# A change to a kernel

A Trainium2 kernel in raw Bass. Each change is traced through the code before it is run; then its result is given, and at the end why.

## The inputs

From the reference program:

~~~python
D_MODEL = 1024
BATCH = 1
SEQ = 256
DEPTH = 1
N_MIXERS = 2
N_ATTN_LAYERS = (DEPTH + N_MIXERS - 1) // N_MIXERS
N_FOURIER_LAYERS = DEPTH // N_MIXERS
N_DIFF_HEADS = 8
DIFF_HEAD_DIM = D_MODEL // N_DIFF_HEADS // 2
DIFF_V_DIM = 2 * DIFF_HEAD_DIM
Q_BLOCK = 128
N_FOURIER_GROUPS = 4
FOURIER_GROUP_DIM = D_MODEL // N_FOURIER_GROUPS
N_EXPERT_GROUPS = 4
EXPERTS_PER_GROUP = 4
N_EXPERTS = N_EXPERT_GROUPS * EXPERTS_PER_GROUP
EXPERT_TOP_K = 2
D_EXPERT = D_MODEL // 2
N_ADA = 6
ADA_INIT_SCALE = 0.5
EPS = 1e-6
N_ATTN_HEADS = 8
ATTN_HEAD_DIM = 64
KV_LATENT = 256
N_IDX_HEADS = 8
IDX_HEAD_DIM = 32
TOPK_MAX = 256
N_RWKV_HEADS = 8
RWKV_HEAD_DIM = 64
DECAY_LORA = 64
AAA_LORA = 64
GATE_LORA = 160
N_GROUPS = 4
EXPERTS_PER_GROUP_2 = 8
N_EXPERTS_2 = N_GROUPS * EXPERTS_PER_GROUP_2
D_EXPERT_2 = 512
TOP_K_EXPERTS = 2
NORM_EPS = 1e-6
GN_EPS = 64e-5
ATTN_W = N_ATTN_HEADS * ATTN_HEAD_DIM
RWKV_W = N_RWKV_HEADS * RWKV_HEAD_DIM
IDX_Q_W = N_IDX_HEADS * IDX_HEAD_DIM
def setup_inputs(seed=0):
    out = dict(first_inputs(seed))
    for name, value in second_inputs(seed + 1).items():
        if name != "x":
            out[name + "_2"] = value
    return out
def setup_inputs(seed=0):
    import zlib
    import numpy as np
    out = dict(_drawn_inputs(seed))
    spreads = {}
    factors = {'norm_mix': 6.666,
     'norm_ffn': 4.158,
     'attn_lam_q1': 3.155,
     'attn_lam_k1': 102.712,
     'attn_lam_q2': 6.639,
     'attn_lam_k2': 8.0,
     'attn_subln': 4.716,
     'router_group_b': 8.0,
     'router_expert_b': 7.964,
     'mix_norm_g_2': 4.313,
     'kv_norm_g_2': 28.621,
     'q_norm_g_2': 30.375,
     'k_norm_g_2': 32.938,
     'rwkv_w2_2': 5.41,
     'rwkv_a0_2': 7.459,
     'rwkv_k_k_2': 200.0,
     'rwkv_k_a_2': 8.0,
     'rwkv_ln_w_2': 200.0,
     'rwkv_ln_b_2': 197.439,
     'moe_norm_g_2': 14.388,
     'router_expert_bias_2': 32.474,
     'rwkv_w0_2': 2.686}
    for name, (base, spread) in spreads.items():
        noise = np.random.default_rng([zlib.crc32(name.encode()), seed]).standard_normal(out[name].shape)
        drawn = base * np.exp(spread * noise) if base else spread * noise
        out[name] = __import__('jax').numpy.asarray(drawn.astype(out[name].dtype))
    for name, factor in factors.items():
        out[name] = (out[name] * factor).astype(out[name].dtype)
    return out
~~~

## The kernel

This version passes the check below. Parts that the changes do not touch are left out, as marked.

~~~python
import math
from contextlib import ExitStack
import numpy as np
import concourse.bass as bass
from concourse import mybir
F32 = mybir.dt.float32
I32 = mybir.dt.int32
ALU = mybir.AluOpType
ACT = mybir.ActivationFunctionType
X = mybir.AxisListType.X
P = 128
S = 256
D = 1024
NT = S // P
KC = D // P
# ... lines 16 to 32 left out
def build(nc, inp, out, debug=None, until=99):
    ctx = ExitStack()
    with ctx:
# ... lines 36 to 38 left out
        def sem(name):
            if name not in sems:
                sems[name] = nc.alloc_semaphore(name)
            return sems[name]
# ... lines 43 to 71 left out
        before = sb("before", P)
# ... lines 73 to 89 left out
        ps = [ctx.enter_context(nc.psum_tensor(f"ps{i}", [P, 512], F32)) for i in range(8)]
# ... lines 91 to 109 left out
        def colP(name):
            i = PERM_COLS.index(name)
            return colsP[:, i * KC:(i + 1) * KC]
        def load_perm(sp):
            vectors = (inp["norm_ffn"][0], inp["ada_b"][0, 3 * D:4 * D], inp["ada_b"][0, 4 * D:5 * D],
                       inp["moe_norm_g_2"][0], inp["ada_b_2"][0, 3 * D:4 * D], inp["ada_b_2"][0, 4 * D:5 * D])
            for i, src in enumerate(vectors):
# ... lines 117 to 191 left out
        def ada_columns(pe, vecs, bank, name, chunks=None, perm=False):
            for n, m in enumerate(vecs):
# ... lines 194 to 224 left out
        def rms_vector(v, n, out3, weight=None, name="xn_ready", perm=False):
# ... lines 226 to 230 left out
            for t in range(NT):
# ... lines 232 to 235 left out
                elif weight is None:
# ... lines 237 to 317 left out
        def start_sync(sp):
            for i, name in enumerate(("c", "c_2")):
# ... lines 320 to 335 left out
            for i, name in enumerate(("q_norm_g_2", "k_norm_g_2")):
# ... lines 337 to 345 left out
            for i, name in enumerate(("attn_lam_q1", "attn_lam_k1", "attn_lam_q2", "attn_lam_k2")):
# ... lines 347 to 438 left out
        if True:
            def attention_sync(sp):
# ... lines 441 to 447 left out
                for i, m in enumerate((2, 5)):
# ... lines 449 to 599 left out
            def attention_vector(v):
# ... lines 601 to 623 left out
                def first(u):
# ... lines 625 to 650 left out
                for h in range(H + 1):
# ... lines 652 to 658 left out
                    if h:
                        first(a)
                        fill(1)
                        first(b)
# ... lines 663 to 707 left out
        def output_tensor(pe):
            pe.wait_ge(sem("g_out"), 1)
            for n, step in enumerate(OT_STEPS):
# ... lines 711 to 723 left out
            for g in range(4):
# ... lines 725 to 727 left out
                for i, c in enumerate(OT_ORDER):
# ... lines 729 to 743 left out
        def output_scalar(act):
            for step in OT_STEPS:
                if step[0] in OT_SCALAR:
                    act.wait_ge(sem("oT_psum"), OT_STEPS.index(step) + 1)
# ... lines 748 to 753 left out
        def output_vector(v):
            norm_heads(v, 1, slice(H - 1, H))
            for step in OT_STEPS:
                if step[0] not in OT_SCALAR:
                    v.wait_ge(sem("oT_psum"), OT_STEPS.index(step) + 1)
# ... lines 759 to 1167 left out
        def experts(k, ne, sides=None, afterwards=None, ahead=True):
# ... lines 1169 to 1199 left out
            def load_weights(sp, e, j, pair, par):
                w = MOE[k][j][bass.ds(2 * pair + e, 1), :, :].rearrange("o (p c) n -> p (o c n)", p=P)
                sp.dma_start(flat(e, j, par), w).then_inc(loaded(e, j, par), 16)
            def load_spared(sp, pair, it, par):
                if not isinstance(it, int):
                    sp.wait_ge(sem("gate_used" + n), it - 1)
                for e in SPARE:
                    load_weights(sp, e, 0, pair, par)
            def load_rest(sp, pair, it, par):
                for j in range(3):
                    for e in range(2):
                        if j or e not in SPARE:
                            sp.wait_ge(sem(("gate_used", "up_used", "down_used")[j] + n), it)
                            load_weights(sp, e, j, pair, par)
# ... lines 1214 to 1451 left out
        LORA, GATE0 = 6, 7
# ... lines 1453 to 1457 left out
        def shifted_product(pe, m, halves=(0, 1)):
# ... lines 1459 to 1461 left out
            if o == 0 and 0 in halves:
                p2_ready(pe, i)
# ... lines 1464 to 1483 left out
        for i in range(GATE0 + 4):
            count[i % MIX_CELLS] += 4 if i == LORA else 1
            p2_loads[i] = 16 * count[i % MIX_CELLS]
        def p2_ready(pe, i):
            pe.wait_ge(sem(f"p2_loaded{i % MIX_CELLS}"), p2_loads[i])
# ... lines 1489 to 1505 left out
        with nc.Block() as block:
            @block.sync
            def _(sp):
                for i in range(4):
                    p2_load(sp, i, p2(i), w_cols(w_in, *pieces[i]))
                for i, (a, m) in enumerate(((g_b[0:1, 0, :], 2), (g_b[0:1, 1, :], 5), (xn_sb[0:1, 0:D], 3), (xn_sb[0:1, D:2 * D], 4))):
# ... lines 1512 to 1563 left out
            def _(pe):
# ... lines 1565 to 1567 left out
                for t in range(NT):
                    if t == 0:
                        p2_ready(pe, 0)
# ... lines 1571 to 1574 left out
                p2_ready(pe, 1)
# ... lines 1576 to 1661 left out
        def load_gates(sp, i):
            p2_load(sp, GATE0 + i, p2(GATE0 + i), w_cols(w_in, GA0 + i * 512, GA0 + (i + 1) * 512))
        gates_sb = p2(GATE0).rearrange("p (k t) (w n) -> p w k t n", t=NT, w=4)
        with nc.Block() as block:
# ... lines 1666 to 1831 left out
            def _(v):
# ... lines 1833 to 1891 left out
                def first(u):
# ... lines 1893 to 1909 left out
                first(0)
                first(1)
                for u in range(17):
                    if u + 2 < 16:
                        first(u + 2)
# ... lines 1915 to 1942 left out
        with nc.Block() as block:
# ... lines 1944 to 1948 left out
            def _(pe):
                p2_ready(pe, LORA)
# ... lines 1951 to 1977 left out
                p2_ready(pe, GATE0)
                for m in range(4):
                    for t in range(NT):
                        for c in range(KC):
                            last = pe.matmul(ps[2 + m // 2][:, (m % 2) * S + t * P:(m % 2) * S + (t + 1) * P],
                                             p2(GATE0)[:, c, m * P:(m + 1) * P], hT[:, c, t * P:(t + 1) * P],
                                             start=(c == 0), stop=(c == KC - 1))
                    if m % 2:
                        last.then_inc(sem("side_gate"), 1)
# ... lines 1987 to 1992 left out
                pe.wait_ge(sem("side_gate_out"), 2)
# ... lines 1994 to 2001 left out
            def _(act):
# ... lines 2003 to 2028 left out
                act.activation(eP, LL, ACT.Exp).then_inc(sem("eP"), 1)
                act.activation(eN, LL, ACT.Exp, scale=-1.0).then_inc(sem("eN"), 1)
                act.wait_ge(sem("logprev"), 1)
                act.activation(ePrev, ePrev, ACT.Exp).then_inc(sem("ePrev"), 1)
                for n in range(2):
                    act.wait_ge(sem("side_gate"), n + 1)
                    act.activation(gates_sb[:, 0, 2 * n:2 * n + 2, :, :], ps[2 + n][:, :].rearrange("p (k t n) -> p k t n", k=2, t=NT),
                                   ACT.Sigmoid).then_inc(sem("side_gate_out"), 1)
                tok(1, 2)
                tok(2, 4)
                tok(3, 0)
            @block.vector
            def _(v):
                v_step(v.tensor_scalar(omka, colB("rwkv_k_a_2", 0, 4), -1.0, 1.0, ALU.mult, ALU.add))
                for c in range(4):
                    ins = v.tensor_scalar(ch4(kk)[:, c, :], k_[:, c, :], colB("rwkv_k_k_2", c), None, ALU.mult)
                v_step(ins)
                v.tensor_tensor(t2_, kk, kk, ALU.mult).then_inc(sem("kk_sq"), 1)
                v.wait_ge(sem("wa_out"), 4)
                v_step(v.tensor_scalar(ePrev, ePrev, -EXPM, None, ALU.mult))
                v.wait_ge(sem("scan_mask"), 1)
                v.tensor_tensor_scan(LL, t1, ePrev, 0.0, ALU.mult, ALU.add).then_inc(sem("logdecay"), 1)
                v.wait_ge(sem("logdecay"), 1)
                v.tensor_tensor(ePrev, LL, ePrev, ALU.subtract).then_inc(sem("logprev"), 1)
                v.wait_ge(sem("wa_out"), 8)
                for c in range(4):
                    ins = v.tensor_scalar(ch4(t1)[:, c, :], ch4(aa)[:, c, :], colB("rwkv_k_a_2", c), omka[:, c:c + 1],
                                          ALU.mult, ALU.add)
                v_step(ins)
                v_step(v.tensor_tensor(k_, k_, ch4(t1), ALU.mult))
                v.wait_ge(sem("kk_root"), 1)
                v_step(v.tensor_scalar(bonus, bonus, 1e-12, None, ALU.max))
                v_step(v.reciprocal(bonus, bonus))
                v_step(v.tensor_tensor(kk, kk, bonus, ALU.mult))
                for c in range(4):
                    ins = v.scalar_tensor_tensor(ch4(t2_)[:, c, :], k_[:, c, :], colB("rwkv_r_k_2", c), r_[:, c, :],
                                                 ALU.mult, ALU.mult)
                ins.then_inc(sem("rk_done"), 1)
                v.wait_ge(sem("eN"), 1)
                v.tensor_tensor(ch4(kT_), k_, ch4(eN), ALU.mult).then_inc(sem("tilde"), 1)
                v_step(v.tensor_tensor(t1, kk, aa, ALU.mult))
                v.tensor_tensor(bT_, t1, eN, ALU.mult).then_inc(sem("tilde"), 1)
                v.wait_ge(sem("ePrev"), 1)
                v.scalar_tensor_tensor(aT_, kk, -1.0, ePrev, ALU.mult, ALU.mult).then_inc(sem("tilde"), 1)
                v.wait_ge(sem("eP"), 1)
                v_step(v.tensor_tensor(ch4(rT_), r_, ch4(eP), ALU.mult))
                v_step(v.tensor_copy(wC, ch4(eP).rearrange("p c (n i) -> p c n i", i=C)[:, :, :, C - 1]))
                v.wait_ge(sem("bonus_psum"), 1)
                for n in range(2):
                    v_step(v.tensor_tensor(bonus[:, n * 512:(n + 1) * 512].rearrange("p (c s) -> p c s", c=2),
                                           ps[6 + n][:, :].rearrange("p (c s) -> p c s", c=2), v_[:, 2 * n:2 * n + 2, :], ALU.mult))
        if debug and until <= 7.1:
            debug(nc, sem, locals())
            return
        rbT = ring[:, 4 * CELL:4 * CELL + 2048].rearrange("p (u n) -> p u n", u=16)
        HT = ring[:, 4 * CELL + 2048:4 * CELL + 3072].rearrange("p (u n) -> p u n", u=8)
        Gs = acc[:, 0:1024].rearrange("p (t h d) -> p t h d", t=NT, h=8)
        Yv = acc[:, 1024:2048].rearrange("p (t h d) -> p t h d", t=NT, h=8)
        y_tok = acc[:, 2048:3072].rearrange("p (t h d) -> p t h d", t=NT, h=8)
        MT = side[:, 4096:6144].rearrange("p (q c d) -> p q c d", q=4, c=NC)
        NN = ring[:, c5:c5 + 2048].rearrange("p (q c d) -> p q c d", q=4, c=NC)
        SS = side[:, 2048:4096].rearrange("p (q c d) -> p q c d", q=4, c=NC)
        W2 = [acc[:, 4096 + i * 1024:4096 + (i + 1) * 1024] for i in range(2)]
        exp_v = [side[:, 6144 + i * 512:6144 + (i + 1) * 512] for i in range(2)]
        exp_g = [ring[:, c5 + 2048 + i * 256:c5 + 2048 + (i + 1) * 256] for i in range(2)]
        AKT = [ring[:, c5 + 2560 + i * 128:c5 + 2560 + (i + 1) * 128] for i in range(2)]
        RKT = [ring[:, c5 + 2816 + i * 128:c5 + 2816 + (i + 1) * 128] for i in range(2)]
        branch_w = [cell(i, 4, 1024) for i in range(2)]
        QA, QTA, QB, QTB, PTA, PTB, OTM, UH = range(8)
        with nc.Block() as block:
            def mat(b, i, n=1):
                return W2[b][:, i * P:(i + n) * P]
            def inst(u):
                h, t = 2 * (u // 4) + u % 2, u // 2 % NT
                jo = (h % 2) * 64
                return h, t, slice(jo, jo + 64), h // 2, u % 2
            @block.sync
            def _(sp):
                load_gates(sp, 3)
                for i, name in enumerate(("w_branch_attn_2", "w_branch_rwkv_2")):
# ... lines 2109 to 2115 stand in the diff
            def _(pool):
                cm = chunk_of.unsqueeze(2).broadcast_to((P, 4, 64))
                for u in range(16):
                    h, t, js, q, b = inst(u)
                    if u >= 2:
                        pool.wait_ge(sem("i_maps"), u - 1)
                    for i, src in enumerate((b_tk, v_tk)):
                        p_step(pool.tensor_tensor(exp_v[b][:, i * S:(i + 1) * S].rearrange("p (c d) -> p c d", c=4),
                                                  src[:, t, h * 64:(h + 1) * 64].unsqueeze(1).broadcast_to((P, 4, 64)), cm, ALU.mult))
                    pool.memset(small[:, 60:61], 0.0).then_inc(sem("i_spread"), 1)
                    pool.wait_ge(sem("i_spread"), u + 1)
            @block.tensor
            def _(pe):
                def start_(u):
                    if u >= 2:
                        pe.wait_ge(sem("i_end"), u)
                    for i in range(3):
                        for w in (u, u + 1):
                            h, t, js, q, b = inst(w)
                            T = slice(t * P, (t + 1) * P)
                            left = (bT_, kT_, aT_)[i]
                            last = pe.matmul(ps[4 * b + i][:, 0:(S, S, P)[i]], ch4(left)[js, q, T],
                                             tl[js, 0:2, q, T] if i < 2 else ch4(bT_)[js, q, T], start=True, stop=True)
                            if i == 2:
                                last.then_inc(sem("i_prod"), 1)
                def maps(u):
                    pe.wait_ge(sem("i_gh"), u + 2)
                    pe.wait_ge(sem("i_spread"), u + 2)
                    for i in range(3):
                        for w in (u, u + 1):
                            h, t, js, q, b = inst(w)
                            hs = slice(h * 64, (h + 1) * 64)
                            left = (mat(b, UH)[:, 64:P], b_tk[:, t, hs], k_tk[:, t, hs])[i]
                            right = (exp_v[b][:, 0:S], exp_g[b], exp_v[b][:, S:2 * S])[i]
                            last = pe.matmul(ps[4 * b + 2][js, min(i, 1) * S:(min(i, 1) + 1) * S], left, right,
                                             start=(i < 2), stop=(i != 1))
                            if i == 2:
                                last.then_inc(sem("i_maps"), 1)
                def steps(u):
                    h, t, js, q, b = inst(u)
                    B = 4 * b
                    hs = slice(h * 64, (h + 1) * 64)
                    def level(n, Q, QT, last_level):
                        def f():
                            pe.wait_ge(sem(f"i_q{b}"), 4 * (u // 2) + n)
                            if n == 1:
                                pe.wait_ge(sem(f"i_pt{b}"), 5 * (u // 2) + 1)
                            last = pe.matmul(ps[B][:, 0:P], mat(b, QT), mat(b, Q), start=True, stop=True)
                            if not last_level:
                                last = pe.matmul(ps[B][:, P:S], mat(b, Q), mat(b, QT), start=True, stop=True)
                            last.then_inc(sem(f"i_sq{b}"), 1)
                        return f
                    def grow(n, Q, PT):
                        def f():
                            pe.wait_ge(sem(f"i_q{b}"), 4 * (u // 2) + n)
                            pe.wait_ge(sem(f"i_pt{b}"), 5 * (u // 2) + n - 1)
                            pe.matmul(ps[B + 1][:, 0:P], mat(b, Q), mat(b, PT), start=True, stop=True).then_inc(sem(f"i_gr{b}"), 1)
                        return f
                    def off1():
                        pe.wait_ge(sem(f"i_pt{b}"), 5 * (u // 2) + 4)
                        pe.transpose(ps[B + 2][:, 0:P], mat(b, PTB), ident[:, :]).then_inc(sem(f"i_pd{b}"), 1)
                    def off2():
                        pe.wait_ge(sem(f"i_off{b}"), 2 * (u // 2) + 1)
                        pe.matmul(ps[B + 2][:, P:S], mat(b, OTM), mat(b, QA), start=True, stop=True).then_inc(sem(f"i_xt{b}"), 1)
                        pe.wait_ge(sem("side_gate_out"), 2 + 3 * (u // 2) + (1, 0)[b])
                        pe.matmul(ps[B + 3][:, 0:64], AKT[b], v_tk[:, t, hs], start=True, stop=True)
                        pe.matmul(ps[B + 3][:, 64:128], RKT[b], v_tk[:, t, hs], start=True, stop=True).then_inc(sem(f"i_u{b}"), 1)
                    def off3():
                        pe.wait_ge(sem(f"i_off{b}"), 2 * (u // 2) + 2)
                        pe.matmul(ps[B + 1][:, 0:P], mat(b, QB), mat(b, PTB), start=True, stop=True).then_inc(sem(f"i_gr{b}"), 1)
                    def solve():
                        pe.wait_ge(sem(f"i_pt{b}"), 5 * (u // 2) + 5)
                        pe.wait_ge(sem(f"i_ud{b}"), u // 2 + 1)
                        pe.matmul(ps[B][:, 0:64], mat(b, PTA), mat(b, UH)[:, 0:64], start=True, stop=True)
                        pe.matmul(ps[B][:, 64:P], mat(b, PTA), a_tk[:, t, hs], start=True, stop=True)
                        pe.matmul(ps[B + 1][js, 0:P], a_tk[:, t, hs], mat(b, PTA), start=True, stop=True).then_inc(sem("i_sol"), 1)
# ... lines 2192 to 2215 stand in the diff
                    h, t, js, q, b = inst(u)
                    B = 4 * b
                    def sq(n, dst):
                        def f():
                            act.wait_ge(sem(f"i_sq{b}"), 3 * (u // 2) + n)
                            k = 2 if n < 3 else 1
                            act.activation(mat(b, dst, k), ps[B][:, 0:k * P], ACT.Copy).then_inc(sem(f"i_q{b}"), 1)
                        return f
                    def uh():
                        act.wait_ge(sem(f"i_u{b}"), u // 2 + 1)
                        act.activation(mat(b, UH)[:, 0:64], ps[B + 3][:, 0:64], ACT.Copy)
                        act.activation(Yv[:, t, h, :], ps[B + 3][:, 64:P], ACT.Copy).then_inc(sem(f"i_ud{b}"), 1)
                    def sol():
                        act.wait_ge(sem("i_sol"), u + 1)
                        act.activation(HT[js, 2 * q + t, :], ps[B + 1][js, 0:P], ACT.Copy)
                    def nmap():
                        act.wait_ge(sem("i_maps"), u + 1)
                        act.wait_ge(sem("i_mdone"), u + 1)
                        act.activation(NN[js, q, 4 * t:4 * t + 4, :], ps[B + 2][js, S:2 * S].rearrange("p (c d) -> p c d", c=4),
                                       ACT.Copy).then_inc(sem("i_end"), 1)
                    return [sq(1, QB), sq(2, QA), sq(3, QB), uh, sol, nmap]
                for c in range(4):
                    act.activation(ch4(bonus)[:, c, :], ch4(bonus)[:, c, :], ACT.Identity, bias=colB("rwkv_ln_b_2", c))
                def gate_sigmoid(i):
                    m, t = 4 + i // NT, i % NT
                    act.wait_ge(sem("side_gate"), 2 + i + 1)
# ... lines 2242 to 2249 stand in the diff
            @block.vector
            def _(v):
                def steps(u):
                    h, t, js, q, b = inst(u)
                    B = 4 * b
                    def first():
                        v.wait_ge(sem("i_prod"), u + 1)
                        v.tensor_tensor(mat(b, QTA), ps[B][:, P:S], M_16, ALU.mult)
                        v_step(v.tensor_tensor(mat(b, QA), ps[B + 2][:, 0:P], M_16L, ALU.mult))
                        v.tensor_tensor(mat(b, PTA), mat(b, QTA), ident[:, :], ALU.add).then_inc(sem(f"i_q{b}"), 1)
                        v.wait_ge(sem(f"i_q{b}"), 4 * (u // 2) + 1)
                        v.tensor_tensor(rbT[:, 2 * h + t, :], ps[B][:, 0:P], M_INCL, ALU.mult)
                        v.tensor_tensor(mat(b, OTM), ps[B][:, P:S], M_OFF, ALU.mult)
                        v.tensor_tensor(RKT[b], ps[B + 1][:, 0:P], M_INCL, ALU.mult)
                        v.tensor_tensor(AKT[b], ps[B + 1][:, P:S], M_STRICT, ALU.mult).then_inc(sem(f"i_pt{b}"), 1)
                    def grown(n, src, dst):
                        def f():
                            v.wait_ge(sem(f"i_gr{b}"), 4 * (u // 2) + n)
                            v.tensor_tensor(mat(b, dst), ps[B + 1][:, 0:P], mat(b, src), ALU.add).then_inc(sem(f"i_pt{b}"), 1)
                            v.wait_ge(sem(f"i_pt{b}"), 5 * (u // 2) + n + 1)
                        return f
                    def pd():
                        v.wait_ge(sem(f"i_pd{b}"), u // 2 + 1)
                        v.tensor_copy(mat(b, QA), ps[B + 2][:, 0:P]).then_inc(sem(f"i_off{b}"), 1)
                    def xt():
                        v.wait_ge(sem(f"i_xt{b}"), u // 2 + 1)
                        v.tensor_copy(mat(b, QB), ps[B + 2][:, P:S]).then_inc(sem(f"i_off{b}"), 1)
                    def sol():
                        v.wait_ge(sem("i_sol"), u + 1)
                        v_step(v.tensor_copy(Gs[:, t, h, :], ps[B][:, 0:64]))
                        v.tensor_copy(mat(b, UH)[:, 64:P], ps[B][:, 64:P])
                        v.tensor_tensor(exp_g[b].rearrange("p (c d) -> p c d", c=4),
                                        Gs[:, t, h, :].unsqueeze(1).broadcast_to((P, 4, 64)),
                                        chunk_of.unsqueeze(2).broadcast_to((P, 4, 64)), ALU.mult).then_inc(sem("i_gh"), 1)
                    def maps():
                        v.wait_ge(sem("i_maps"), u + 1)
                        v.tensor_tensor(MT[js, q, 4 * t:4 * t + 4, :], ps[B + 2][js, 0:S].rearrange("p (c d) -> p c d", c=4),
                                        ident[js, js].unsqueeze(1).broadcast_to((64, 4, 64)), ALU.add).then_inc(sem("i_mdone"), 1)
                    return [first, grown(1, PTA, PTB), grown(2, PTB, PTA), grown(3, PTA, PTB), pd, xt, grown(4, PTB, PTA), sol, maps]
                for pair in range(8):
                    for fa, fb in zip(steps(2 * pair), steps(2 * pair + 1)):
                        fa()
                        fb()
        if debug and until <= 7.2:
            debug(nc, sem, locals())
            return
        sa_sb = [acc[:, 4096 + t * 512:4096 + (t + 1) * 512].rearrange("p (h d) -> p h d", h=8) for t in range(NT)]
        sq7 = acc[:, 5120:6144]
        st7 = small[:, 24:40]
        y_flat = acc[:, 2048:3072].rearrange("p (t d) -> p t d", t=NT)
        orT = ch4(side[:, 0:1024])
        out_w = [cell(2), side[:, CELL:2 * CELL].rearrange("p (c n) -> p c n", c=KC)]
        with nc.Block() as block:
            @block.sync
            def _(sp):
                sp.dma_start(out_w[0], w_cols(inp["w_out_2"][0], 0, 512)).then_inc(sem("out_loaded0"), 16)
            @block.tensor
            def _(pe):
                def attn_branch(m):
                    if m == 0:
                        pe.wait_ge(sem("branch_loaded0"), 16)
                    if m >= 2:
                        pe.wait_ge(sem("gated"), m - 1)
                    for c in range(4):
                        last = pe.matmul(ps[5 + m % 2][:, 0:S], branch_w[0][:, c, m * P:(m + 1) * P], oaT[:, c, :],
                                         start=(c == 0), stop=(c == 3))
                    last.then_inc(sem("attn_branch"), 1)
                def gate_row(i):
                    if i:
                        pe.wait_ge(sem("g2_out"), i)
                    pe.matmul(ps[7][:, :], ones[:, :], g_b[:, i // 2, i % 2 * 512:(i % 2 + 1) * 512], start=True, stop=True).then_inc(
                        sem("g2_psum"), 1)
                def mod_columns(n):
                    if n == 0:
                        pe.wait_ge(sem("g2_out"), 4)
                    vec = xn_sb[:, n * D:(n + 1) * D].rearrange("p (q c) -> p c q", c=KC)
                    for c in range(KC):
                        last = pe.matmul(ps[7][:, n * KC + c:n * KC + c + 1], vec[:, c, :], ones[:, 0:1], start=True, stop=True)
                    if n:
                        last.then_inc(sem("modc2_psum"), 1)
                pe.wait_ge(sem("state_zero"), 1)
                for c in range(NC - 1):
                    if c:
# ... lines 2333 to 2544 left out
~~~

## The check

Each version is built for the chip and then run in the instruction-level simulator with its race detector on. The run must end, and the outputs must be finite and agree with the reference within bounds. A version can fail by a data race, a semaphore race, a deadlock, NaN or inf, wrong values, a read of memory that it has not written, or a refusal by the build. The simulator fills memory that was never written with NaN and refuses most reads of bytes that still belong to an earlier tile. The race detector takes semaphore waits and drains, with what follows from them, as order. Queue order serves between TensorE's matmuls and transposes, except in the row-tile case below; on another engine it does not order a compute instruction's write after an earlier compute instruction's read, whatever the distance. It also counts as data races, when nothing orders them, two engines on one PSUM bank and 32-partition quadrant, reads included; two matmuls from different row tiles of one tiling mode into one bank and quadrant; and two Pool instructions in which different Q7 cores both read or both write the same 16 partitions, the cores being counted from each operand's start partition. A wait on an engine's compute instruction covers its earlier compute instructions. Most reads of SBUF or PSUM bytes last written under another tensor's name are refused, padding included.

## Change 1, to the kernel above

~~~diff
--- before.py
+++ after.py
@@ -2109,7 +2109,8 @@
                     sp.wait_ge(sem("side_gate"), 2 + 8 * (i + 1))
                     sp.dma_start(branch_w[i], inp[name][0].rearrange("(c p) n -> p c n", p=P)).then_inc(
                         sem(f"branch_loaded{i}"), 16)
-            GATE_AFTER = (0, 10, 11)
+            GATE_STEPS = ({0: (0, 2), 1: (2, 4), 2: (4, 6), 3: (6, 8)}, {4: (0, 2), 5: (2, 4), 6: (4, 6), 7: (6, 8)},
+                          {9: (0, 3), 10: (3, 6), 11: (6, 8)})
             def gate_bank(i):
                 return ps[(3, 3, 7)[i % 3]][:, P:2 * P]
             @block.gpsimd
@@ -2192,24 +2193,29 @@
                     return [lambda: None if u % 2 else start_(u), level(1, QA, QTA, False), level(2, QB, QTB, False),
                             grow(2, QB, PTA), level(3, QA, QTA, True), grow(3, QA, PTB), grow(4, QB, PTA), off1, off2, off3,
                             solve, lambda: maps(u - 1) if u % 2 else None]
-                def gate_product(i):
+                def gate_product(i, first, end):
                     m, t = 4 + i // NT, i % NT
-                    if i % 8 == 0:
-                        p2_ready(pe, GATE0 + m // 4)
-                    if i % 3 == 0 and i:
-                        pe.wait_ge(sem("side_gate_out"), 2 + i - 1)
-                    if i % 3 == 2:
-                        pe.wait_ge(sem("i_ud1"), i // 3 + 1)
-                    for c in range(KC):
+                    if first == 0:
+                        if i % 8 == 0:
+                            p2_ready(pe, GATE0 + m // 4)
+                        if i % 3 == 0 and i:
+                            pe.wait_ge(sem("side_gate_out"), 2 + i - 1)
+                        if i % 3 == 1:
+                            pe.wait_ge(sem("side_gate_out"), 2 + i)
+                        if i % 3 == 2:
+                            pe.wait_ge(sem("i_ud1"), i // 3 + 1)
+                    for c in range(first, end):
                         last = pe.matmul(gate_bank(i), p2(GATE0 + m // 4)[:, c, (m % 4) * P:(m % 4 + 1) * P],
                                          hT[:, c, t * P:(t + 1) * P], start=(c == 0), stop=(c == KC - 1))
-                    last.then_inc(sem("side_gate"), 1)
+                    if end == KC:
+                        last.then_inc(sem("side_gate"), 1)
                 for pair in range(8):
                     for k, (fa, fb) in enumerate(zip(steps(2 * pair), steps(2 * pair + 1))):
                         fa()
                         fb()
-                        if k in GATE_AFTER:
-                            gate_product(3 * pair + GATE_AFTER.index(k))
+                        for i, part in enumerate(GATE_STEPS):
+                            if k in part:
+                                gate_product(3 * pair + i, *part[k])
             @block.scalar
             def _(act):
                 def steps(u):
@@ -2242,8 +2248,8 @@
                     act.activation(gates_sb[:, m // 4, m % 4, t, :], gate_bank(i), ACT.Sigmoid).then_inc(sem("side_gate_out"), 1)
                 for pair in range(8):
                     for k, (fa, fb) in enumerate(zip(steps(2 * pair), steps(2 * pair + 1))):
-                        if k in (0, 5):
-                            gate_sigmoid(3 * pair + k // 5)
+                        if k in (2, 3):
+                            gate_sigmoid(3 * pair + k - 2)
                         fa()
                         fb()
                     gate_sigmoid(3 * pair + 2)
~~~

### Trace

1. Hunks in order.
 - Hunk 1: `GATE_AFTER` becomes `GATE_STEPS`. Product 3p runs at k=0..3, product 3p+1 at k=4..7, product 3p+2 at k=9..11. `gate_bank` is unchanged: `ps[3]`, `ps[3]`, `ps[7]`, columns 128:256.
 - Hunk 2: `gate_product(i, first, end)` emits a slice of the eight c matmuls. Waits stand only at `first == 0`, with a new one for i%3==1 on `side_gate_out`. `side_gate` is incremented only at `end == KC`.
 - Hunk 3: on ScalarE, sigmoid 3p moves from before step 0 to before step 2 (`sq(3, QB)`). Sigmoid 3p+1 moves from before step 5 (`nmap`) to before step 3 (`uh`).

2. Chunk coverage. Product 0 runs (0,2),(2,4),(4,6),(6,8), and product 1 the same. Product 2 runs (0,3),(3,6),(6,8). Each covers c=0..7 once, with start at c=0 and stop at c=7. Each gives one `side_gate` increment, in the order 3p, 3p+1, 3p+2, so the sigmoid waits of `2 + i + 1` still name the right product. Counts agree.

3. Could an interleaved matmul clear the has_written bits of an open group? By the Trainium skill's PSUM page, a first_mm clears the whole 2 KiB bank over the written quadrants. Bank 3 is otherwise written only by `off2` for b=0 (`ps[B + 3]`), at k=8. Product 0 is open over k=0..3 and product 1 over k=4..7, both closed before k=8. Bank 7 is written by `off2` for b=1 at k=8, and product 2 opens at k=9. `start_` and `maps` touch banks 0-2 and 4-6. No group is cut.

4. Product 0 against earlier readers of bank 3, with p=1, i=3. It waits `side_gate_out` >= 2+3-1 = 4, which is sigmoid 1 of pair 0. The pair 0 `uh` read of `ps[3]` is covered by `solve` at k=10, which waits `i_ud0` >= 1. For p=0, `pe.wait_ge(sem("side_gate_out"), 2)` is the old block's level, and the bank is untouched in this block. Ordered.

5. Product 1 against sigmoid 0. Both use columns 128:256 of bank 3. The new wait is `pe.wait_ge(sem("side_gate_out"), 2 + i)`: for i=1 it is 3, for i=10 it is 12, for i=22 it is 24. The value after sigmoid i-1 is 2+i, so sigmoid 3p has finished. That overwrite is guarded.

6. Product 2 on bank 7: at k=9 it waits `i_ud1` >= p+1, raised by ScalarE's `uh` for b=1, the reader of `ps[7][:, 0:128]`. The previous product 2 was read by sigmoid 3p-1, and `off2` for b=1 waits 2+3p, which includes it. For p=3 that is 11, after nine sigmoids, i=0..8. Bank 7 is sound.

7. Is there a cycle of waits? Take pair 0.
 - ScalarE `sq1` and `sq2` need TensorE k=1 and k=2.
 - Sigmoid 0 needs k=3, whose `grow(2, QB, PTA)` needs `i_q` >= 2 (`sq1`).
 - At k=4, `level(3)` needs `i_q` >= 3 (`sq2`), then product 1 waits for sigmoid 0, which needs only k=3.
 - `sq3` needs k=4's level, issued before product 1's wait.
 - Sigmoid 1 needs product 1 to end at k=7. Those steps need `sq3` and VectorE's grown steps, which come earlier.
 - `uh` needs `off2` at k=8, after sigmoid 1. Product 2 then needs `uh` of b=1.
 No cycle appears.

8. Now `off2` for b=0 against sigmoid 1. Product 1 used to be issued after k=10, behind `off2`. Now it is complete at k=7 and its reader runs near k=8. The unchanged line in `off2` is `pe.wait_ge(sem("side_gate_out"), 2 + 3 * (u // 2) + (1, 0)[b])`. For pair 0, b=0 it asks for 3, which is reached by sigmoid 0. Sigmoid 1 raises it to 4. Next come `pe.matmul(ps[B + 3][:, 0:64], AKT[b], ...)` and the RKT matmul into `ps[3][:, 64:128]`, all 128 partitions. Meanwhile ScalarE runs `act.activation(gates_sb[...], gate_bank(1), ACT.Sigmoid)`, a read of `ps[3][:, 128:256]`. The columns are disjoint, but the bank and the four quadrants are the same, which the check counts as a race.

9. Does another wait order the two? Candidates before the `off2` matmul:
 - `i_off0` >= 1 comes from VectorE `pd`, which waits `i_pd0` from `off1` at k=7.
 - `off1` waits `i_pt0` >= 4, from `grown(3, ...)`, which waits `i_gr0` >= 3, from `grow(4)`, which waits `i_q0` >= 4, ScalarE's `sq3`.
 - `sq3` is ahead of sigmoid 1 in ScalarE's queue, so a wait on it says nothing about sigmoid 1.
 - Product 1's own wait reaches only sigmoid 0.
 In the other direction, sigmoid 1 waits `side_gate` >= 4, raised by product 1's last matmul at k=7, before `off2`. It does not cover `off2`. Neither direction is ordered.

10. Middle and last trips. Pair 4: `off2` waits 15, while sigmoid 13 brings the count to 16. Pair 7: it waits 24, while sigmoid 22 brings it to 25. The gap of one recurs in all eight pairs. No later wait repairs it, and pair 0 already exposes it.

11. Remaining places. `p2_ready` stays before the first matmul of products 0, 8 and 16 (8%3=2, at k=9). The sync waits on `side_gate` for the branch weights keep their counts. The lines after `load_gates(sp, 3)`'s start are partly left out and are not needed for the finding. Sigmoid output addresses are unchanged.

12. Weighing. Deadlock, has_written damage and miscounts are closed. The open fault is the bank 3 pair: TensorE writes in `off2` (b=0) against ScalarE's read in sigmoid 3p+1, unordered from pair 0 on. A detector that takes semaphore waits and drains, with what follows from them, as order reports it whatever the timing, and it comes before any value comparison. The forecast is a data race through a PSUM bank conflict.

Verdict before the run: it fails with a data race (chance of passing: 4 in 100).

### Result

The version failed with a data race.

~~~text
PsumBankConflict: PSUM bank conflict (core 0): Activation READ(ps3) and the earlier PE WRITE(ps3) both use PSUM bank 3, partitions 0-31, and nothing orders them: the earlier instruction is PE instruction #1637 and engine Activation is only synchronized with PE instructions through #1634.
Prior Instruction I-4209 :  PE Matmult out=[dt.float32@ps3_set+64:[[512, 128], [1, 64]]] in=[dt.float32@side_set:[[8192, 128], [1, 64]], dt.float32@ring_set+23296:[[24576, 128], [1, 128]]] start_tensor_calc=True stop_tensor_calc=True tile_size=(128, 128) tile_position=(0, 0)  update:S[i_u0]++1
Current Instruction I-5011 : ACT Activation wait:S[side_gate]>=4 out=[dt.float32@ring_set+12928:[[24576, 128], [1, 128]]] in=[dt.float32@ps3_set+128:[[512, 128], [1, 128]], 0, 1, 0] func=ActivationFunctionType.Sigmoid  update:S[side_gate_out]++1
~~~

## Trying a fix

Step 8 found it. PE instruction #1637 is `off2`'s RKT matmul into `ps3` at column 64, raising `i_u0`; the Activation waiting `side_gate` >= 4 is sigmoid 1. The `off2` wait must count sigmoid 3p+1, so the b=0 offset becomes 2; b=1 already covers its earlier reader.

~~~diff
--- before.py
+++ after.py
@@ -2179,5 +2179,5 @@
                         pe.wait_ge(sem(f"i_off{b}"), 2 * (u // 2) + 1)
                         pe.matmul(ps[B + 2][:, P:S], mat(b, OTM), mat(b, QA), start=True, stop=True).then_inc(sem(f"i_xt{b}"), 1)
-                        pe.wait_ge(sem("side_gate_out"), 2 + 3 * (u // 2) + (1, 0)[b])
+                        pe.wait_ge(sem("side_gate_out"), 2 + 3 * (u // 2) + (2, 0)[b])
                         pe.matmul(ps[B + 3][:, 0:64], AKT[b], v_tk[:, t, hs], start=True, stop=True)
                         pe.matmul(ps[B + 3][:, 64:128], RKT[b], v_tk[:, t, hs], start=True, stop=True).then_inc(sem(f"i_u{b}"), 1)
~~~

For b=0 the wait becomes 4 in pair 0 and 25 in pair 7, exactly the level after sigmoid 3p+1, so its bank 3 read precedes both `off2` writes. Product 3p+1 ends at k=7, and its sigmoid stands before `uh`, so no cycle forms. Bank 7 keeps its order through 2 + 3p and `i_ud1`. The remaining risk is a second fault hidden behind this one, perhaps in a left-out line, and it looks small. Chance of passing: 93 in 100.

The patched version passed the check.

The pass confirms that the wait for sigmoid 3p+1 orders the bank 3 pair in all eight pairs, with no deadlock and no second fault under the check; the patched version was not run on a chip. The patch cures the fault and keeps the split products. It gives up only the overlap of sigmoid 3p+1 with the two `off2` matmuls into `ps[3]` and what TensorE issues behind them. No other place needs mending.

## Why change 1 failed

The deciding rule, in the check and the Trainium skill's PSUM page, goes by bank and quadrant, so disjoint columns do not help. Before the change, product 3p+1 was issued after k=10, behind `off2`, so its sigmoid's `side_gate` wait covered the `off2` writes.

A chip would be at risk too: that page measures `PSUM_COLLISION`, status 1004 and wrong reads for overlapping TensorE writes and ScalarE reads. Whether these two overlap in time was not run.

The trace in hindsight. The forecast of a data race was right, and by the true cause. Steps 8 and 9 decided it, and both hold: the wait in `off2` stops one sigmoid short, and nothing else orders the pair. The waits 3, 12 and 24 in step 5, 11 in step 6, and the pairs 15/16 and 24/25 in step 10 hold when recounted. Step 11 is wrong that the sync lines after `load_gates(sp, 3)` are partly left out: the loop's head stands in the kernel and its body in the first hunk. Nothing rested on that. The failing run showed the race in pair 0 alone and could not speak for the later pairs or for step 7. The patched version ran to its end with a stricter wait in `off2`, which bears out step 7's finding that the waits form no cycle.

To carry over. When a filler matmul group is moved earlier past another writer of its PSUM bank, recompute the other writer's wait against the count raised by the moved group's reader. Disjoint columns of one bank do not separate a TensorE write from a ScalarE read in the same quadrant.
